# A change to a kernel

A Trainium2 kernel in raw Bass for eight cores. Each change is traced through the code before it is run; then its result is given, and at the end why.

## The inputs

From the reference program:

~~~python
D_MODEL = 1024
BATCH = 4
SEQ = 8192
DEPTH = 1
N_MEM = 256
HEAD_DIM = 64
N_ATTN_HEADS = 8
N_MEM_HEADS = 4
POOL_WINDOWS = (2, 4, 8, 16)
N_POOL_GROUPS = 4
POOL_GROUP_DIM = 64
D_ATTN = N_ATTN_HEADS * HEAD_DIM
D_POOL = N_POOL_GROUPS * POOL_GROUP_DIM
D_XMEM = N_MEM_HEADS * HEAD_DIM
D_MIX = D_ATTN + D_POOL + D_XMEM
D_IN = 3 * D_ATTN + D_POOL + D_XMEM
DILATED = ((128, 1), (512, 4), (2048, 16))
BLK = 128
D_FF = 4 * D_MODEL
EPS = 1e-6
kernel_name = 'hymba_dilated_pool_memory_layer'
def setup_inputs(seed: int = 0) -> dict:
    key = jax.random.key(seed)
    ks = jax.random.split(key, 13)
    def nrm(k, shape, fan_in):
        return jax.random.normal(k, shape, jnp.float32) * (fan_in ** -0.5)
    def gain(k, shape):
        return 1.0 + 0.1 * jax.random.normal(k, shape, jnp.float32)
    return {
        'x': jax.random.normal(ks[0], (BATCH, SEQ, D_MODEL), jnp.float32),
        'mem': jax.random.normal(ks[1], (BATCH, N_MEM, D_MODEL), jnp.float32),
        'g_mix': gain(ks[2], (DEPTH, D_MODEL)),
        'w_in': nrm(ks[3], (DEPTH, D_MODEL, D_IN), D_MODEL),
        'g_mem': gain(ks[4], (DEPTH, D_MODEL)),
        'w_mem_kv': nrm(ks[5], (DEPTH, D_MODEL, 2 * D_XMEM), D_MODEL),
        'w_pool': nrm(ks[6], (DEPTH, N_POOL_GROUPS, POOL_GROUP_DIM, POOL_GROUP_DIM), POOL_GROUP_DIM),
        'pool_scale': gain(ks[7], (DEPTH, D_POOL)),
        'w_out': nrm(ks[8], (DEPTH, D_MIX, D_MODEL), D_MIX),
        'g_ffn': gain(ks[9], (DEPTH, D_MODEL)),
        'w_ff1': nrm(ks[10], (DEPTH, D_MODEL, D_FF), D_MODEL),
        'w_ff2': nrm(ks[11], (DEPTH, D_FF, D_MODEL), D_FF),
        'g_final': gain(ks[12], (D_MODEL,)),
    }
~~~

## The kernel

This version passes the check below. Parts that the changes do not touch are left out, as marked.

~~~python
import numpy as np
from contextlib import ExitStack
import concourse.bass as bass
import concourse.mybir as mybir
from concourse.bass_utils import run_bass_kernel_spmd
F32 = mybir.dt.float32
BF16 = mybir.dt.bfloat16
AF = mybir.ActivationFunctionType
ALU = mybir.AluOpType
D = 1024
SEQ = 8192
NB = 4
TOK = 512
NHALO = 4
NOWN = 8
EPS = 1e-6
NRING = 3
KSLOTS = 5
P_V, P_K, P_Q, P_UM = 0, 1, 2, 3
P_WOUT = 4
# ... lines 21 to 24 left out
G_MIX, G_FFN, G_FIN, G_MEM = 0, 1, 2, 3
class Buf:
    __slots__ = ("name", "w", "r")
    def __init__(self, name):
        self.name = name
        self.w = None
        self.r = []
class DmaSem:
    __slots__ = ("sem", "val")
    def __init__(self, sem):
        self.sem = sem
        self.val = 0
class Tracker:
    def __init__(self, nc, es):
        self.nc = nc
        self.eng = {"pe": nc.tensor, "act": nc.scalar, "dve": nc.vector,
                    "pool": nc.gpsimd, "sp": nc.sync}
        self.sem = {k: es.enter_context(nc.semaphore("sem_" + k)) for k in self.eng}
        self.cnt = {k: 0 for k in self.eng}
        self.waited = {}
        self.nwaits = 0
        self.ninst = {k: 0 for k in self.eng}
    def wait(self, e, tok):
        if tok is None:
            return
        sem, val, prod = tok
        if prod == "pe" and e == "pe":
            return
        key = (e, id(sem))
        if self.waited.get(key, 0) >= val:
            return
        self.waited[key] = val
        self.eng[e].wait_ge(sem, val)
        self.nwaits += 1
    def _pre(self, e, reads, writes):
        for b in reads:
            self.wait(e, b.w)
        for b in writes:
            self.wait(e, b.w)
            for t in b.r:
                self.wait(e, t)
# ... lines 66 to 71 left out
    def op(self, e, fn, reads=(), writes=(), mark=True):
        self._pre(e, reads, writes)
        ins = fn()
        self.ninst[e] += 1
        if mark:
            self.cnt[e] += 1
            ins.then_inc(self.sem[e], 1)
            tok = (self.sem[e], self.cnt[e], e)
        else:
            tok = (self.sem[e], self.cnt[e] + 1, e)
        self._post(tok, reads, writes)
        return tok
    def dma(self, e, dsem, out, in_, reads=(), writes=(), **kw):
        self._pre(e, reads, writes)
        ins = self.eng[e].dma_start(out=out, in_=in_, **kw)
        self.ninst[e] += 1
        dsem.val += 16
        ins.then_inc(dsem.sem, 16)
        tok = (dsem.sem, dsem.val, "dma")
        self._post(tok, reads, writes)
        return tok
def build_nc(n_own=NOWN, races=False):
    nc = bass.Bass("TRN2", target_bir_lowering=False, **(dict(detect_race_conditions=True) if races else {}))
    NT = NHALO + n_own
    def din(name, shape, dtype=F32):
        return nc.dram_tensor(name, shape, dtype, kind="ExternalInput").ap()
    xh = din("xh", [NHALO + NOWN, 128, 8, TOK])
# ... lines 99 to 101 left out
    gcol = din("gcol", [128, 4, 8])
# ... lines 103 to 105 left out
    csm = din("csm", [128, 8])
    cpc = din("cpc", [128, 2, 16])
    outd = nc.dram_tensor("out", [NOWN, 128, 8, TOK], F32, kind="ExternalOutput").ap()
    sc = nc.dram_tensor("wscratch", [NPIECES, 128, 4096], BF16).ap()
    vs = nc.dram_tensor("vscratch", [2, TOK, 768], BF16).ap()
    with ExitStack() as es:
        T = Tracker(nc, es)
        def sb(name, shape, dtype):
            return es.enter_context(nc.sbuf_tensor(name, shape, dtype))
        def psum(name, shape, dtype):
            return es.enter_context(nc.psum_tensor(name, shape, dtype))
        def dsem(name):
            return DmaSem(es.enter_context(nc.semaphore(name)))
        def bufs(name, n):
            return [Buf(f"{name}{i}") for i in range(n)]
        ring = [sb(f"ring{i}", [128, 4096], BF16) for i in range(NRING)]
        b_ring = bufs("ring", NRING)
        ring_sem = [dsem(f"ringsem{i}") for i in range(NRING)]
        cast_sem = [dsem(f"castsem{i}") for i in range(NRING)]
        wb_sem = [dsem(f"wbsem{i}") for i in range(NRING)]
        KT = sb("KT", [128, 4, KSLOTS * TOK], BF16)
        b_KT = bufs("KT", KSLOTS)
        Vd1 = sb("Vd1", [128, 5, 4 * 192], BF16)
        b_Vd1 = bufs("Vd1_", 5)
        Vd4 = sb("Vd4", [128, KSLOTS, 4, 4 * 192], BF16)
        b_Vd4 = bufs("Vd4_", KSLOTS)
# ... lines 132 to 135 left out
        U = sb("U", [128, 2, 16 + TOK], F32)
        b_U = Buf("U")
# ... lines 138 to 140 left out
        b_dT = Buf("dT")
        yT = sb("yT", [128, 8, TOK], BF16)
        b_yT = bufs("yT", 8)
# ... lines 144 to 146 left out
        X = [sb(f"X{i}", [128, 8, TOK], F32) for i in range(2)]
        b_X = [bufs(f"X{i}_", 8) for i in range(2)]
        x_sem = {q: [[dsem(f"xsem_{q}{i}_{h}") for h in range(2)] for i in range(3)] for q in ("sp", "pool")}
        out_sem = [[dsem(f"osem{i}_{h}") for h in range(2)] for i in range(2)]
# ... lines 151 to 158 left out
        def xbuf(j):
            return (1, 0, 2, 1, 0, 1)[j] if j <= NHALO + 1 else (j + 1) % 2
        NPB = 4
        Pbuf = [sb(f"P{i}", [128, 2, TOK], BF16) for i in range(NPB)]
        b_P = bufs("P", NPB)
        den = sb("den", [128, TOK], F32)
        val = sb("val", [128, TOK], F32)
        b_den, b_val = bufs("den", 2), bufs("val", 2)
        sq = [sb(f"sq{i}", [128, TOK], F32) for i in range(2)]
        b_sq = bufs("sq", 2)
        acc = [sb(f"acc{i}", [128, TOK], F32) for i in range(2)]
# ... lines 170 to 176 stand in the diff
        wpool = sb("wpool", [128, 2, 128], BF16)
        b_wp = Buf("wpool")
        gc = sb("gc", [128, 4, 8], F32)
        csm_t = sb("csm_t", [128, 8], F32)
        cpc_t = sb("cpc_t", [128, 2, 16], F32)
        b_g = Buf("g")
        ones = sb("ones", [128, 128], F32)
        b_ones = Buf("ones")
        mm = [psum(f"mm{i}", [128, 512], F32) for i in range(2)]
        b_mm = bufs("mm", 2)
        scb = [psum(f"sc{i}", [128, 2, 512], F32) for i in range(2)]
# ... lines 188 to 194 stand in the diff
        vsr_sem = {q: [dsem(f"vsr_{q}{i}") for i in range(2)] for q in ("sp", "pool")}
        vsr1_sem = dsem("vsrnat")
# ... lines 197 to 205 stand in the diff
        T.op("dve", lambda: nc.vector.memset(U[:], 0.0), writes=[b_U])
        T.op("dve", lambda: nc.vector.memset(vmA[:], 1.0), writes=[b_vm])
        def load_x(q, i, src):
            for h in range(2):
                T.dma(q, x_sem[q][i][h], X[i][:, 4 * h:4 * h + 4, :], src[:, 4 * h:4 * h + 4, :],
                      writes=b_X[i][4 * h:4 * h + 4])
        def cast_piece(q_, dsem_, dst, b_dst, idx, wb=None):
            T.dma("pool", dsem_, dst, wall[idx], writes=b_dst)
# ... lines 214 to 219 left out
        q_sem, kvm_sem, mem_sem, c_sem = dsem("qsem"), dsem("kvmsem"), dsem("memsem"), dsem("csem")
        qwb_sem = dsem("qwbsem")
        memf = yT[:].rearrange("p a t -> p (a t)").bitcast(F32).rearrange("p (k t) -> p k t", k=8)
        SLOT = {P_V: 0, P_UM: 1, P_K: 2}
        def load_w(pi):
            T.dma("pool", cast_sem[SLOT[pi]], ring[SLOT[pi]][:], wall[pi], writes=[b_ring[SLOT[pi]]])
        xq_sem = [[dsem(f"xq{i}_{h}") for h in range(4)] for i in range(2)]
        vq_sem, kq_sem = [dsem(f"stv{i}") for i in range(4)], [dsem(f"stk{i}") for i in range(4)]
# ... lines 228 to 231 left out
        st_V = [(flat[:, 0:1024], b_Vd4[3:4]), (flat[:, 1024:2048], b_Vd4[3:5]), (flat[:, 2048:3072], b_Vd4[4:5]),
                (y_st[:, 0:1024], b_yT[0:4])]
        st_K = [(y_st[:, 1024:2048], b_yT[4:8]), (e16_st[:, 0:1024], [b_E16]), (e16_st[:, 1024:2048], [b_E16]),
                (e1_st[:, 0:1024], [b_E])]
        b_stV, b_stK = bufs("stV", 4), bufs("stK", 4)
        b_wq = {P_V: bufs("wqV", 4), P_K: bufs("wqK", 4)}
        def load_quarters(i, src):
            for h in range(4):
                T.dma("sp", xq_sem[i][h], X[i][:, 2 * h:2 * h + 2, :], src[:, 2 * h:2 * h + 2, :],
                      writes=b_X[i][2 * h:2 * h + 2])
        def stage_w(pi, st_, b_st, sems):
            for h in range(4):
                T.dma("sp", sems[h], st_[h][0], wall[pi][:, 1024 * h:1024 * h + 1024], writes=[b_st[h]])
        def cast_w(pi, st_, b_st, h, e):
            out = ring[SLOT[pi]][:, 1024 * h:1024 * h + 1024]
            if e == "act":
                tok = T.op("act", lambda: nc.scalar.copy(out=out, in_=st_[h][0]), reads=[b_st[h]], writes=[b_wq[pi][h]])
            else:
                tok = T.op("dve", lambda: nc.vector.tensor_copy(out=out, in_=st_[h][0]), reads=[b_st[h]],
                           writes=[b_wq[pi][h]])
            for b_ in st_[h][1]:
                b_.r = b_.r + [tok]
            b_ring[SLOT[pi]].w = tok
        def prefill4(s_):
# ... lines 256 to 277 stand in the diff
        def load_q():
            T.dma("pool", q_sem, aT_lo, wall[P_Q], writes=b_aT[0:8] + b_X[2])
        def const_loads():
            T.dma("pool", c_sem, wpool[:], cwpool, writes=[b_wp])
            T.dma("pool", c_sem, E1[:], cE1, writes=[b_E])
            T.dma("pool", c_sem, E16[:], cE16, writes=[b_E16])
            b_wp.w = b_E.w = b_E16.w
        def write_back(pi):
            if pi == P_Q:
                T.dma("sp", qwb_sem, sc[pi], aT_lo, reads=b_aT[0:8], writes=[b_scp[pi]])
            else:
                s_ = SLOT[pi]
                T.dma("sp", wb_sem[s_], sc[pi], ring[s_][:], reads=[b_ring[s_]], writes=[b_scp[pi]])
# ... lines 291 to 303 left out
        def ring_issue():
# ... lines 305 to 309 left out
            if idx in done:
                T.dma("sp", ring_sem[s], ring[s][:], sc[idx], reads=[b_scp[idx]], writes=[b_ring[s]])
                return
            T.dma("pool", cast_sem[s], ring[s][:], wall[idx], writes=[b_ring[s]])
            if turn.get(idx, 0) == j - NHALO:
                done.add(idx)
                T.dma("sp", wb_sem[s], sc[idx], ring[s][:], reads=[b_ring[s]], writes=[b_scp[idx]])
# ... lines 317 to 325 left out
        def next_mm():
            i = cnt["mm"] % 2
            cnt["mm"] += 1
            return mm[i], b_mm[i]
        def mm_ops(out_ap, b_out, trip, lo=0, hi=None):
            n = len(trip)
            hi = n if hi is None else hi
            for i in range(lo, hi):
                l, r, rd = trip[i]
                T.op("pe", lambda: nc.tensor.matmul(out_ap, lhsT=l, rhs=r, start=(i == 0), stop=(i == n - 1)),
                     reads=rd, writes=[b_out], mark=(i == n - 1))
        def evac(e, out, in_, reads, writes):
            if e == "act":
                T.op("act", lambda: nc.scalar.copy(out=out, in_=in_), reads=reads, writes=writes)
            else:
                T.op("dve", lambda: nc.vector.tensor_copy(out=out, in_=in_), reads=reads, writes=writes)
        class LN:
# ... lines 343 to 349 stand in the diff
                cnt["sq"] += 1
                s_, bs_ = self.sq[i][0][:, 0:self.n], self.sq[i][1]
                T.op("act", lambda: nc.scalar.activation(out=s_, in_=self.x3[:, k, :], func=AF.Square),
                     reads=[self.b_x[k]], writes=[bs_])
                if k == 0:
# ... lines 355 to 363 left out
            def stat(self):
                m_, bm_ = next_mm()
                mm_ops(m_[:, 0:self.n], bm_, [(ones[:], self.acc, [b_ones] + self.b_acc)])
                self.rstd(m_, bm_)
            def rstd(self, m_, bm_):
                T.op("act", lambda: nc.scalar.activation(out=self.acc, in_=m_[:, 0:self.n], func=AF.Ln, bias=EPS),
                     reads=[bm_], writes=self.b_acc)
                T.op("act", lambda: nc.scalar.activation(out=self.acc, in_=self.acc, func=AF.Exp, scale=-0.5),
                     reads=self.b_acc, writes=self.b_acc)
            def gain(self, k, in_place=False):
                g_ = gc[:, self.gi, k:k + 1]
# ... lines 375 to 385 stand in the diff
                     reads=self.b_acc, writes=[self.b_x[k]])
            def norm(self, k):
# ... lines 388 to 394 stand in the diff
            return hT, b_hT
        def stage_A(j):
            h3, bh = hbuf(j)
# ... lines 398 to 404 stand in the diff
            slot = j % KSLOTS
            groups = []
            st = {}
            def take(name, pi):
                if j <= NHALO + 1 and pi == P_Q:
                    st[name] = (aT_lo.rearrange("p (k c) -> p k c", k=8), b_aT[0:8])
                elif j <= NHALO + 1:
                    s = SLOT[pi]
                    st[name] = (ring[s][:].rearrange("p (k c) -> p k c", k=8), [b_ring[s]])
                else:
                    piece, b_ = ring_take(pi)
                    st[name] = (piece[:].rearrange("p (k c) -> p k c", k=8), [b_])
            def sweep(trips, outs, q):
                for k in (2 * q, 2 * q + 1):
# ... lines 419 to 437 stand in the diff
                        take("u", P_UM)
                    pk, bp = st["u"]
                    sweep([[(pk[:, k, ol * 128:(ol + 1) * 128], h3[:, k, :], bp + [bh[k]]) for k in range(8)]
                           for ol in range(4)], SC_EARLY, q)
                    if q == 3:
                        for ol in range(4):
                            fevac(P_UM, ol, *SC_EARLY[ol])
# ... lines 445 to 456 left out
                def f():
                    for h_ in hs:
                        h_()
                return f
            def vhalves(b, last):
                def one():
                    if b == 0:
                        take("v", P_V)
                    pk, bp = st["v"]
                    return ([(h_tok(b, k), pk[:, k, :], bp + [bh[k]]) for k in range(8)],)
# ... lines 467 to 473 stand in the diff
                    dst, bd = vt[:, b, :], [b_vt[b]]
                    bd[0].r = bd[0].r + [t_ for a_ in b_aT[8:16] for t_ in a_.r]
                else:
# ... lines 477 to 488 stand in the diff
                if last:
                    if j > NHALO:
                        ring_issue()
                    if NHALO - 1 <= j <= NHALO:
                        read_v()
            def read_v():
                for t_ in toks:
                    T.wait(vq, t_)
                T.dma(vq, vsr_sem[vq][j % 2], Vd4[:, slot, :, :].rearrange("p r e -> p (r e)"),
                      vs[j % 2].rearrange("(c r) e -> c (r e)", r=4), reads=[b_vs[j % 2]], writes=[b_Vd4[slot]])
                if j == NHALO + 1:
                    for a_ in b_aT[8:16]:
                        a_.r = a_.r + toks
                    T.dma(vq, vsr1_sem, Vd1[:, 0:4, :], vs[j % 2].rearrange("(b p) e -> p b e", p=128),
                          reads=[b_vs[j % 2]], writes=b_Vd1[0:4])
            toks = []
            vq = "sp" if j <= NHALO + 1 else "pool"
            def fhalves(name, pi, ol, last):
                def one():
                    if name not in st:
                        take(name, pi)
                    pk, bp = st[name]
                    return ([(pk[:, k, ol * 128:(ol + 1) * 128], h3[:, k, :], bp + [bh[k]]) for k in range(8)],)
                def out(m_, bm_):
                    fevac(pi, ol, m_[:], bm_)
                    if last and own and not (j == NHALO or (j == NHALO + 1 and pi == P_Q)):
                        ring_issue()
# ... lines 516 to 531 stand in the diff
                elif pi == P_Q:
                    evac("act", Q[:, ol, :].rearrange("p (r c) -> p r c", r=4),
                         m_.rearrange("p (c r) -> p r c", r=4), [bm_], [b_Q[ol]])
                elif ol < 2:
                    evac("act" if j == NHALO else "dve", U[:, ol, 16:16 + TOK], m_, [bm_], [b_U])
# ... lines 537 to 543 stand in the diff
                under += [h_ for ol in range(4) for h_ in fhalves("k", P_K, ol, ol == 3)]
                under += [h_ for ol in range(2) for h_ in fhalves("q", P_Q, ol, False)]
                return under, [fgroup("q", P_Q, ol, ol == 3) for ol in range(2, 4)], read_v
# ... lines 547 to 559 stand in the diff
            for mp in range(2):
                for kc in range(2):
                    batches.append(dict(
                        qk=[(0, 4, kmT[:, mp, kc * 128:(kc + 1) * 128], QM[:, mp, :])], qk_reads=[b_km, b_QM[mp]],
                        mask=None, pv=[(0, 4, vmA[:, kc, :], None)], v0=mp * 192, pv_reads=[b_vm],
# ... lines 565 to 594 left out
        def front(bt):
            si, pi = cnt["sc"] % 2, cnt["P"] % NPB
            cnt["sc"] += 1
            cnt["P"] += 1
            s_, bs_, P_, bP_ = scb[si], b_sc[si], Pbuf[pi], b_P[pi]
# ... lines 600 to 619 left out
        def back(bt):
            P_, bP_ = bt["P"]
            n = len(bt["pv"])
            for hh in range(2):
                v0 = bt["v0"] + 64 * hh
                for i, (sec, ns, l, oo) in enumerate(bt["pv"]):
# ... lines 626 to 631 left out
                    elif oo is not None:
                        o_ = o_[:, 128 * oo[1]:128 * oo[1] + 128]
# ... lines 634 to 639 left out
            ch = bt["post"]
# ... lines 641 to 650 left out
        def pool_steps(j):
# ... lines 652 to 656 left out
            def add(out, in0, in1, rd, wr):
                ops.append(lambda: T.op("dve", lambda: nc.vector.tensor_tensor(out=out, in0=in0, in1=in1, op=ALU.add),
                                        reads=rd, writes=wr))
            for ch in range(2):
# ... lines 661 to 676 left out
                for s_, bs_, p0 in halves:
                    ops.append(lambda s_=s_, bs_=bs_, p0=p0, ch=ch, Uc=Uc, inv=inv: T.op(
                        "dve", lambda: nc.vector.scalar_tensor_tensor(
                            out=dT[p0:p0 + 64, ch, :].rearrange("p (r c) -> p r c", r=4),
# ... lines 681 to 687 stand in the diff
                cnt["sc"] += 1
                for ch in range(2):
                    mm_ops(s_[:, ch, :], bs_, [(wpool[:, ch, :], dT[:, ch, :], [b_wp, b_dT])])
# ... lines 691 to 697 stand in the diff
            T.op("dve", lambda: nc.vector.tensor_copy(out=U[:, :, 0:16], in_=U[:, :, TOK:TOK + 16]),
                 reads=[b_U], writes=[b_U])
        KORD = [6, 7, 4, 5, 0, 1, 2, 3]
        def stage_I(j):
            xi, bxi = X[j % 2], b_X[j % 2]
            st = {}
            def group(d):
                def f():
                    if d % 4 == 0:
                        piece, b_ = ring_take(P_WOUT + d // 4)
                        st["p"] = (piece[:].rearrange("p (k c) -> p k c", k=8), b_)
                    pk, bp = st["p"]
                    m_, bm_ = next_mm()
                    c0 = (d % 4) * 128
                    mm_ops(m_[:], bm_, [(pk[:, k, c0:c0 + 128], yT[:, k, :], [bp, b_yT[k]]) for k in KORD])
                    T.op("dve", lambda: nc.vector.tensor_tensor(out=xi[:, d, :], in0=xi[:, d, :], in1=m_[:], op=ALU.add),
                         reads=[bm_], writes=[bxi[d]])
                    if d % 4 == 3:
                        ring_issue()
                return f
            return [group(d) for d in range(8)]
        def load_last():
            dst = hT[:].rearrange("p a t -> p (a t)")
            if P_FF2 + 7 in done:
                T.dma("sp", last_sem[0], dst, sc[P_FF2 + 7], reads=[b_scp[P_FF2 + 7]], writes=b_hT)
            else:
                T.dma("pool", kvm_sem, dst, wall[P_FF2 + 7], writes=b_hT)
        PARTS = [(0, 256), (256, 384), (384, 512)]
        b_last = [bufs(f"last{i}_", 8) for i in range(len(PARTS))]
        def stage_K(j, late=None, parts=None):
            xi, bxi = X[j % 2], b_X[j % 2]
            groups = []
            st = {}
# ... lines 731 to 738 left out
            def ff1(f_):
                def f():
                    release()
                    if f_ % 4 == 0:
                        piece, b_ = ring_take(P_FF1 + f_ // 4)
# ... lines 744 to 813 left out
        def store(j, h):
            i = j % 2
            T.dma("pool", out_sem[i][h], outd[j - NHALO][:, 4 * h:4 * h + 4, :], X[i][:, 4 * h:4 * h + 4, :],
                  reads=b_X[i][4 * h:4 * h + 4])
        def run(groups, side):
            side = sorted(side, key=lambda t: t[0])
            p = 0
            for s, g in enumerate(groups):
                while p < len(side) and side[p][0] <= s:
                    side[p][1]()
                    p += 1
                g()
            while p < len(side):
                side[p][1]()
                p += 1
# ... lines 829 to 866 left out
        def mem_groups():
            pk = aT_hi.rearrange("p (k c) -> p k c", k=8)
# ... lines 869 to 873 left out
            ln = LN(memf, b_yT, G_MEM, MemOut(), b_mT, (val, b_val), n=256, early=True)
# ... lines 875 to 879 left out
            def vgroup(kc):
                m_, bm_ = next_mm()
                mm_ops(m_[:, 0:256], bm_, [(mT[k][:, kc * 128:(kc + 1) * 128], pk[:, k, 256:512], b_aT[8:16] + [b_mT[k]])
                                           for k in range(8)])
                evac("dve", vmA[:, kc, :].rearrange("p (c s d) -> p c s d", c=2, s=3)[:, :, 0::2, :],
                     m_[:, 0:256].rearrange("p (c s d) -> p c s d", c=2, s=2), [bm_], [b_vm])
            return ln, [lambda: kgroup(0), lambda: kgroup(1), lambda: vgroup(0), lambda: vgroup(1)]
        lns = [stage_A(j) for j in range(NHALO + 2)]
        def squares(ln, at, d, lo=0, hi=8):
# ... lines 889 to 967 stand in the diff
        side = [(8, lambda: [T.wait("sp", (T.sem["pe"], T.cnt["pe"], "pe"))]
                 + [write_back(p_) for p_ in (P_V, P_K, P_UM, P_Q)])]
        side += ln_side(mln, 0, 0.3, 4, 4.2, 0.3)
        if two:
            side += ln_side(lns[j + 1], 7, 0.5, 15.8, 16, 0.5)
        pst = pool_steps(j)
        side += [(5.5 + 0.6 * i_, f) for i_, f in enumerate(pst[:-1])] + [(16.5, pst[-1])]
        run(stage_B(j)[0] + mg, side)
# ... lines 976 to 981 stand in the diff
        else:
            for _ in range(3):
                ring_issue()
            att_over(j, [])
            tail = []
        fin = None
        last_sem = [dsem(f"lastsem{k}") for k in range(8)]
        for j in range(NHALO, NT):
            last = j + 1 == NT
# ... lines 991 to 993 left out
            groups = stage_I(j) + (tail if first else [] if last else nb[0])
# ... lines 995 to 997 left out
            if last:
                side = [(d + 1.2, lambda d=d: ln2.gain(d)) for d in range(8)]
                side += [(d + 1.5, lambda d=d: ln2.square(d)) for d in range(8)]
            else:
                side = [(d + 2, lambda d=d: ln2.square(d)) for d in range(8)]
# ... lines 1003 to 1012 left out
            side = [] if last else [(50 + 2 * d + 0.5, lambda d=d: fin.square(d)) for d in range(8)]
# ... lines 1014 to 1021 left out
            if last:
# ... lines 1023 to 1030 left out
                for i, (lo, hi) in enumerate(PARTS):
# ... lines 1032 to 1036 left out
                    def put(n_, k, i=i, lo=lo, hi=hi):
                        T.dma("sp" if n_ % 2 == 0 or i + 1 < len(PARTS) else "act", last_sem[k], outd[n_own - 1][:, k, lo:hi], xl[:, k, lo:hi],
# ... lines 1039 to 1058 left out
        for d_ in last_sem:
            nc.sync.wait_ge(d_.sem, d_.val)
        for i in range(2):
            for h in range(2):
                nc.sync.wait_ge(out_sem[i][h].sem, out_sem[i][h].val)
        for d_ in wb_sem + [qwb_sem]:
            nc.sync.wait_ge(d_.sem, d_.val)
# ... lines 1066 to 1104 left out
    gcol = np.stack([f(g).reshape(8, 128).T for g in (g_mix[0], g_ffn[0], g_final, g_mem[0])], axis=1)
# ... lines 1106 to 1120 left out
    for ch in range(2):
# ... lines 1122 to 1128 left out
    for core in range(8):
        b, half = core // 2, core % 2
        xh = np.zeros(((NHALO + NOWN) * TOK, D), np.float32)
# ... lines 1132 to 1135 left out
        csm = np.zeros((128, 8), np.float32)
        csm[:, 0] = float(half)
        cpc = np.ones((128, 2, 16), np.float32)
        for ch in range(2):
# ... lines 1140 to 1147 left out
        m.update(xh=_feature_major(xh, False), xr=_feature_major(xh[NHALO * TOK:], True),
                 memd=np.ascontiguousarray(mem[b].reshape(256, 8, 128).transpose(2, 1, 0)), csm=csm, cpc=cpc)
# ... lines 1150 to 1160 left out
    for core in range(8):
# ... lines 1162 to 1164 left out
~~~

## The check

Each version is built for the chip and then run in the instruction-level simulator with its race detector on. The run must end, and the outputs must be finite and agree with the reference within bounds. A version can fail by a data race, a semaphore race, a deadlock, NaN or inf, wrong values, a read of memory that it has not written, or a refusal by the build. The simulator fills memory that was never written with NaN and refuses most reads of bytes that still belong to an earlier tile.

## Change 1, to the kernel above

~~~diff
--- before.py
+++ after.py
@@ -170,7 +170,8 @@
         b_acc = bufs("acc", 2)
         ACC = [(acc[i], [b_acc[i]]) for i in range(2)]
         SQ = [(sq[i], b_sq[i]) for i in range(2)]
-        SQ_EARLY = SQ + [(Pbuf[i][:].rearrange("p h t -> p (h t)").bitcast(F32), b_P[i]) for i in range(2)]
+        SQ_HALO = SQ + [(Pbuf[i][:].rearrange("p h t -> p (h t)").bitcast(F32), b_P[i]) for i in range(NPB)]
+        SQ_EARLY = SQ_HALO[0:4]
         kmT = sb("kmT", [128, 2, 256], BF16)
         vmA = sb("vmA", [128, 2, 2 * 192], BF16)
         b_km, b_vm = Buf("km"), Buf("vm")
@@ -188,7 +189,14 @@
         b_sc = bufs("sc", 2)
         ob = [psum(f"ob{i}", [128, 512], F32) for i in range(2)]
         b_ob = bufs("ob", 2)
-        SC_EARLY = [(scb[i // 2][:, i % 2, :], b_sc[i // 2]) for i in range(4)]
+        b_half = bufs("schalf", 4)
+        SC_EARLY = [(scb[i // 2][:, i % 2, :], b_half[i]) for i in range(4)]
+        def join_halves():
+            for i in range(2):
+                for b_ in b_half[2 * i:2 * i + 2]:
+                    b_sc[i].r = b_sc[i].r + [t_ for t_ in [b_.w] + b_.r if t_ is not None]
+        colr = [sb(f"colr{i}", [128, 4], F32) for i in range(2)]
+        b_colr = bufs("colr", 2)
         b_scp = bufs("scp", NPIECES)
         b_vs = bufs("vs", 2)
         vsw_sem = {q: [dsem(f"vsw_{q}{i}") for i in range(4)] for q in ("sp", "pool")}
@@ -197,9 +205,9 @@
         hv_col = csm_t[:, 0:1]
         cnt = dict(mm=0, sq=0, sc=0, P=0, rt=0)
         g_sem = dsem("gsem")
-        for t_, d_ in ((gc, gcol), (csm_t, csm), (cpc_t, cpc)):
-            T.dma("act", g_sem, t_[:], d_)
-        b_g.w = (g_sem.sem, g_sem.val, "dma")
+        b_gc, b_csm = Buf("gc"), Buf("csm")
+        T.dma("act", dsem("gcsem"), gc[:], gcol, writes=[b_gc])
+        T.dma("act", dsem("csmsem"), csm_t[:], csm, writes=[b_csm])
         T.op("dve", lambda: nc.vector.memset(ones[:], 1.0 / D), writes=[b_ones])
         T.op("act", lambda: nc.scalar.activation(out=sq[0][:, 0:1], in_=ones[:, 0:1], func=AF.Square),
              reads=[b_ones], writes=[b_sq[0]])
@@ -256,22 +264,22 @@
             for r in range(4):
                 T.op("pool", lambda: nc.gpsimd.tensor_copy(
                     out=Vd4[:, s_, r, :].rearrange("p (c s d) -> p c s d", c=4, s=3)[:, :, 1, :],
-                    in_=hv_col.unsqueeze(1).to_broadcast([128, 4, 64])), reads=[b_g], writes=[b_Vd4[s_]])
+                    in_=hv_col.unsqueeze(1).to_broadcast([128, 4, 64])), reads=[b_csm], writes=[b_pre])
+        b_pre = Buf("prefill")
         load_quarters(xbuf(0), xh[0])
+        stage_w(P_K, st_K, b_stK, kq_sem)
         stage_w(P_V, st_V, b_stV, vq_sem)
         load_quarters(xbuf(1), xh[1])
-        stage_w(P_K, st_K, b_stK, kq_sem)
         load_x("sp", xbuf(2), xh[2])
-        prefill4(0)
-        T.wait("pool", b_stK[1].w)
-        load_w(P_UM)
-        prefill4(1)
-        prefill4(2)
+        T.dma("sp", g_sem, cpc_t[:], cpc)
+        b_g.w = (g_sem.sem, g_sem.val, "dma")
+        for i in range(3):
+            prefill4(i)
         for b in range(4):
             g = (4 * (NHALO - 1) + b) % 5
             T.op("pool", lambda: nc.gpsimd.tensor_copy(
                 out=Vd1[:, g, :].rearrange("p (c s d) -> p c s d", c=4, s=3)[:, :, 1, :],
-                in_=hv_col.unsqueeze(1).to_broadcast([128, 4, 64])), reads=[b_g], writes=[b_Vd1[g]])
+                in_=hv_col.unsqueeze(1).to_broadcast([128, 4, 64])), reads=[b_csm], writes=[b_pre])
         def mem_loads():
             T.dma("pool", mem_sem, memf, memd, writes=b_yT)
             T.dma("pool", kvm_sem, aT_hi, wall[P_KVM], writes=b_aT[8:16] + b_X[2])
@@ -343,7 +351,7 @@
             def __init__(self, x3, b_x, gi, out3, b_out, acc_, n=TOK, early=False):
                 self.x3, self.b_x, self.gi, self.out3, self.b_out, self.n = x3, b_x, gi, out3, b_out, n
                 self.acc, self.b_acc = acc_[0][:, 0:n], acc_[1]
-                self.sq = SQ_EARLY if early else SQ
+                self.sq = SQ_HALO if early == "halo" else SQ_EARLY if early else SQ
                 self.first = None
             def square(self, k):
                 i = cnt["sq"] % len(self.sq)
@@ -375,11 +383,11 @@
                 out, b_ = (self.x3, self.b_x) if in_place else (self.out3, self.b_out)
                 if in_place or k % 2 == 0:
                     T.op("act", lambda: nc.scalar.activation(out=out[:, k, :], in_=self.x3[:, k, :], func=AF.Copy, scale=g_),
-                         reads=[self.b_x[k], b_g], writes=[b_[k]])
+                         reads=[self.b_x[k], b_gc], writes=[b_[k]])
                 else:
                     T.op("dve", lambda: nc.vector.tensor_scalar(out=out[:, k, :], in0=self.x3[:, k, :], scalar1=g_,
                                                                 scalar2=None, op0=ALU.mult),
-                         reads=[self.b_x[k], b_g], writes=[b_[k]])
+                         reads=[self.b_x[k], b_gc], writes=[b_[k]])
             def scale(self, k):
                 e = "pool" if k in (2, 4, 7) else "dve"
                 T.op(e, lambda: T.eng[e].tensor_tensor(out=self.x3[:, k, :], in0=self.x3[:, k, :], in1=self.acc, op=ALU.mult),
@@ -388,7 +396,7 @@
                 T.op("dve", lambda: nc.vector.scalar_tensor_tensor(
                     out=self.out3[:, k, :], in0=self.x3[:, k, :], scalar=gc[:, self.gi, k:k + 1], in1=self.acc,
                     op0=ALU.mult, op1=ALU.mult),
-                    reads=[self.b_x[k], b_g] + self.b_acc, writes=[self.b_out[k]])
+                    reads=[self.b_x[k], b_gc] + self.b_acc, writes=[self.b_out[k]])
         def hbuf(j):
             if j <= NHALO + 1 and j % 2 == 1:
                 return h2T, b_h2T
@@ -398,7 +406,7 @@
             i = xbuf(j)
             if j > NHALO + 1:
                 return LN(X[i], b_X[i], G_MIX, h3, bh, ACC[0])
-            return LN(X[i], b_X[i], G_MIX, h3, bh, ACC[j % 2], early=True)
+            return LN(X[i], b_X[i], G_MIX, h3, bh, ACC[j % 2], early="halo" if j <= NHALO else True)
         def stage_B(j):
             own = j >= NHALO
             h3, bh = hbuf(j)
@@ -419,19 +427,7 @@
                     for trip, (o_, bo_) in zip(trips, outs):
                         mm_ops(o_, bo_, trip, k, k + 1)
             def h_tok(b, k):
-                if j < NHALO - 1:
-                    return h3[:, k, :].rearrange("p (a s) -> p a s", s=4)[:, :, b]
                 return h3[:, k, b * 128:(b + 1) * 128]
-            def vsweep(q):
-                def f():
-                    if q == 0:
-                        take("v", P_V)
-                    pk, bp = st["v"]
-                    sweep([[(h_tok(b, k), pk[:, k, :], ([b_wq[P_V][k // 2]] if j == 0 else bp) + [bh[k]])
-                            for k in range(8)] for b in range(4)], SC_EARLY, q)
-                return f
-            def vsweep_out(b, e="act"):
-                vevac(b, b == 3, *SC_EARLY[b], e=e)
             def usweep(q):
                 def f():
                     if q == 0:
@@ -467,7 +463,7 @@
                 return halves(one, lambda m_, bm_: vevac(b, last, m_[:], bm_))
             def vgroup(b, last):
                 return both(vhalves(b, last))
-            def vevac(b, last, m_, bm_, e="act"):
+            def vevac(b, last, m_, bm_, col=None):
                 if j < NHALO - 1:
                     dst, bd = Vd4[:, slot, b, :], [b_Vd4[slot]]
                 elif j == NHALO + 1:
@@ -477,12 +473,18 @@
                     g = (4 * j + b) % 5
                     dst, bd = Vd1[:, g, :], [b_Vd1[g]]
                 d4 = dst.rearrange("p (c s d) -> p c s d", c=4, s=3)
-                evac("dve" if j == NHALO + 1 else e, d4[:, :, 0::2, :],
-                     m_.rearrange("p (c s d) -> p c s d", c=4, s=2), [bm_], bd)
+                m4 = m_.rearrange("p (c s d) -> p c s d", c=4, s=2)
+                if col is not None:
+                    c_, bc_ = col
+                    T.op("act", lambda: nc.scalar.activation(out=d4[:, :, 0::2, :], in_=m4, func=AF.Copy,
+                                                             scale=c_[:, b:b + 1]), reads=[bm_, bc_], writes=bd)
+                else:
+                    evac("dve" if j == NHALO + 1 else "act", d4[:, :, 0::2, :], m4, [bm_], bd)
                 if NHALO <= j <= NHALO + 1:
                     T.op("dve", lambda: nc.vector.memset(d4[:, :, 1, :], 1.0), writes=bd)
                 if j >= NHALO - 1:
                     w_ = vsw_sem[vq][b]
+                    T.wait(vq, b_pre.w)
                     T.dma(vq, w_, vs[j % 2][b * 128:(b + 1) * 128, :], dst,
                           reads=bd, writes=[b_vs[j % 2]] if b == 0 else [])
                     toks.append((w_.sem, w_.val, "dma"))
@@ -516,16 +518,6 @@
                 return halves(one, out)
             def fgroup(name, pi, ol, last):
                 return both(fhalves(name, pi, ol, last))
-            def margin(ol):
-                def f():
-                    if ol == 0:
-                        take("u", P_UM)
-                    pk, bp = st["u"]
-                    m_, bm_ = next_mm()
-                    mm_ops(m_[:, 0:16], bm_, [(pk[:, k, ol * 128:(ol + 1) * 128], h3[:, k, TOK - 16:TOK], bp + [bh[k]])
-                                              for k in range(8)])
-                    evac("dve", U[:, ol, 0:16], m_[:, 0:16], [bm_], [b_U])
-                return f
             def fevac(pi, ol, m_, bm_):
                 if pi == P_K:
                     evac("dve" if j > NHALO else "act", KT[:, ol, slot * TOK:(slot + 1) * TOK], m_, [bm_], [b_KT[slot]])
@@ -537,7 +529,9 @@
                 else:
                     evac("dve" if j == NHALO + 1 else "act", QM[:, ol - 2, :].rearrange("p (r c) -> p r c", r=4),
                          m_.rearrange("p (c r) -> p r c", r=4), [bm_], [b_QM[ol - 2]])
-            groups += [vsweep(q) for q in range(4)] if j < NHALO else [vgroup(b, b == 3) for b in range(4)]
+            if j < NHALO:
+                return vevac
+            groups += [vgroup(b, b == 3) for b in range(4)]
             if j == NHALO + 1:
                 under = [h_ for b in range(4) for h_ in vhalves(b, b == 3)]
                 under += [h_ for ol in range(4) for h_ in fhalves("u", P_UM, ol, ol == 3)]
@@ -547,13 +541,76 @@
             if j == NHALO:
                 groups = [usweep(q) for q in range(4)] + groups
             groups += [fgroup("k", P_K, ol, ol == 3) for ol in range(4)]
-            if own:
-                groups += [fgroup("q", P_Q, ol, ol == 3) for ol in range(4)]
-                if j > NHALO:
-                    groups += [fgroup("u", P_UM, ol, ol == 3) for ol in range(4)]
-            elif j == NHALO - 1:
-                groups += [margin(ol) for ol in range(2)]
-            return groups, (vsweep_out if j < NHALO else read_v)
+            groups += [fgroup("q", P_Q, ol, ol == 3) for ol in range(4)]
+            if j > NHALO:
+                groups += [fgroup("u", P_UM, ol, ol == 3) for ol in range(4)]
+            return groups, read_v
+        class Halo:
+            def __init__(self, j):
+                self.j, self.ln = j, lns[j]
+                self.h3, self.bh = hbuf(j)
+                self.vevac = stage_B(j)
+                self.vb = [(ob[0][:], b_ob[0]), (ob[1][:], b_ob[1]), (mm[1][:], b_mm[1]), (mm[0][:], b_mm[0])]
+                self.col = (colr[j % 2], b_colr[j % 2])
+            def chunk(self, k):
+                if self.j < NHALO:
+                    self.ln.gain(k)
+                self.ln.square(k)
+            def w(self, pi, k):
+                s_ = SLOT[pi]
+                return (ring[s_][:].rearrange("p (k c) -> p k c", k=8)[:, k, :],
+                        [b_wq[pi][k // 2] if self.j == 0 and pi != P_UM else b_ring[s_]])
+            def tok(self, t_, b):
+                if self.j < NHALO - 1:
+                    return t_.rearrange("p (a s) -> p a s", s=4)[:, :, b]
+                return t_[:, b * 128:(b + 1) * 128]
+            def one(self, o_, bo_, k, l, r, rd):
+                T.op("pe", lambda: nc.tensor.matmul(o_, lhsT=l, rhs=r, start=(k == 0), stop=(k == 7)),
+                     reads=rd + [self.bh[k]], writes=[bo_], mark=(k == 7))
+            def ksweep(self, q):
+                for k in (2 * q, 2 * q + 1):
+                    w_, bw = self.w(P_K, k)
+                    for ol in range(4):
+                        self.one(*SC_EARLY[ol], k, w_[:, ol * 128:(ol + 1) * 128], self.h3[:, k, :], bw)
+            def vpart(self, ks, bs):
+                for k in ks:
+                    w_, bw = self.w(P_V, k)
+                    for b in bs:
+                        self.one(*self.vb[b], k, self.tok(self.h3[:, k, :], b), w_, bw)
+            def vsweep(self, q):
+                self.vpart((2 * q, 2 * q + 1), range(3))
+            def vrest(self):
+                self.vpart(range(8), (3,))
+            def stat(self, o_, bo_):
+                mm_ops(o_, bo_, [(ones[:], self.ln.acc, [b_ones] + self.ln.b_acc)])
+                self.ln.rstd(o_, bo_)
+            def kout(self, ol):
+                o_, bo_ = SC_EARLY[ol]
+                T.op("dve", lambda: nc.vector.tensor_tensor(out=KT[:, ol, self.j * TOK:(self.j + 1) * TOK], in0=self.ln.acc,
+                                                            in1=o_, op=ALU.mult),
+                     reads=self.ln.b_acc + [bo_], writes=[b_KT[self.j]])
+            def column(self):
+                o_, bo_ = SC_EARLY[0]
+                for b in range(4):
+                    T.op("pe", lambda: nc.tensor.matmul(o_[:, b:b + 1], lhsT=self.tok(self.ln.acc, b), rhs=ones[:, 0:1],
+                                                        start=True, stop=True),
+                         reads=self.ln.b_acc + [b_ones], writes=[bo_], mark=(b == 3))
+                c_, bc_ = self.col
+                T.op("act", lambda: nc.scalar.activation(out=c_[:], in_=o_[:, 0:4], func=AF.Copy, scale=D / 128.0),
+                     reads=[bo_], writes=[bc_])
+            def vout(self, b):
+                self.vevac(b, b == 3, *self.vb[b], col=self.col)
+            def margin(self):
+                o_, bo_ = SC_EARLY[1]
+                for ol in range(2):
+                    for k in range(8):
+                        w_, bw = self.w(P_UM, k)
+                        self.one(o_[:, 16 * ol:16 * ol + 16], bo_, k, w_[:, ol * 128:(ol + 1) * 128],
+                                 self.h3[:, k, TOK - 16:TOK], bw)
+                for ol in range(2):
+                    T.op("dve", lambda: nc.vector.tensor_tensor(out=U[:, ol, 0:16], in0=self.ln.acc[:, TOK - 16:TOK],
+                                                                in1=o_[:, 16 * ol:16 * ol + 16], op=ALU.mult),
+                         reads=self.ln.b_acc + [bo_], writes=[b_U])
         def att_batches(j):
             batches = []
             cur, prv = j % KSLOTS, (j - 1) % KSLOTS
@@ -681,7 +738,7 @@
                             in0=s_[p0:p0 + 64, 16:W].rearrange("p (c r) -> p r c", r=4), scalar=inv[p0:p0 + 64, :],
                             in1=Uc[p0:p0 + 64, 16:W].rearrange("p (c r) -> p r c", r=4),
                             op0=ALU.mult, op1=ALU.subtract),
-                        reads=[bs_, b_U, b_g], writes=[b_dT]))
+                        reads=[bs_, b_U, b_csm], writes=[b_dT]))
             ops.append(u_margin)
             def maps():
                 s_, bs_ = scb[cnt["sc"] % 2], b_sc[cnt["sc"] % 2]
@@ -691,7 +748,7 @@
                 for ch in range(2):
                     T.op("act", lambda: nc.scalar.activation(out=yT[:, 4 + ch, :], in_=s_[:, ch, :], func=AF.Copy,
                                                              scale=csm_t[:, 1 + ch:2 + ch]),
-                         reads=[bs_, b_g], writes=[b_yT[4 + ch]])
+                         reads=[bs_, b_csm], writes=[b_yT[4 + ch]])
             ops.append(maps)
             return ops
         def u_margin():
@@ -889,79 +946,82 @@
             return [(at + d * (k - lo), lambda k=k: ln.square(k)) for k in range(lo, hi)]
         def norms(ln, at, d):
             return [(at + d * k, lambda k=k: ln.norm(k)) for k in range(8)]
-        ln = lns[0]
-        m_, bm_ = next_mm()
-        for h in range(4):
-            (sa, ba), (sb_, bb) = [(t_[:, 0:TOK], b_) for t_, b_ in SQ_EARLY[2 * (h % 2):2 * (h % 2) + 2]]
-            T.op("act", lambda: nc.scalar.activation(out=sa, in_=ln.x3[:, 2 * h, :], func=AF.Square),
-                 reads=[ln.b_x[2 * h]], writes=[ba])
-            if h < 3:
-                T.op("act", lambda: nc.scalar.activation(out=sb_, in_=ln.x3[:, 2 * h + 1, :], func=AF.Square),
-                     reads=[ln.b_x[2 * h + 1]], writes=[bb])
-            else:
-                T.op("dve", lambda: nc.vector.tensor_tensor(out=sb_, in0=ln.x3[:, 2 * h + 1, :],
-                                                            in1=ln.x3[:, 2 * h + 1, :], op=ALU.mult),
-                     reads=[ln.b_x[2 * h + 1]], writes=[bb])
-            T.op("dve", lambda: nc.vector.tensor_tensor(out=sa, in0=sa, in1=sb_, op=ALU.add), reads=[bb], writes=[ba])
-            T.op("pe", lambda: nc.tensor.matmul(m_[:], lhsT=ones[:], rhs=sa, start=(h == 0), stop=(h == 3)),
-                 reads=[b_ones, ba], writes=[bm_])
-        ln.rstd(m_[:], bm_)
-        cast_w(P_V, st_V, b_stV, 0, "dve")
+        H = [Halo(j) for j in range(NHALO)]
+        M0 = (mm[0][:], b_mm[0])
+        t0 = H[0]
+        for k in range(8):
+            t0.chunk(k)
+        load_x("sp", xbuf(3), xh[3])
+        for q in range(4):
+            cast_w(P_K, st_K, b_stK, q, "act")
+            if q == 3:
+                t0.stat(*M0)
+            t0.ksweep(q)
+        cast_w(P_V, st_V, b_stV, 0, "act")
         cast_w(P_V, st_V, b_stV, 1, "dve")
-        cast_w(P_V, st_V, b_stV, 2, "act")
-        cast_w(P_V, st_V, b_stV, 3, "act")
-        g0, out0 = stage_B(0)
+        for ol in range(4):
+            t0.kout(ol)
+        for q in (2, 3):
+            cast_w(P_V, st_V, b_stV, q, "act")
         for q in range(4):
-            ln.norm(2 * q)
-            ln.norm(2 * q + 1)
-            g0[q]()
-        load_x("sp", xbuf(3), xh[3])
-        ln = lns[1]
-        for k in range(8):
-            ln.square(k)
-        out0(0)
-        out0(1)
-        ln.stat()
-        out0(2)
-        out0(3, "dve")
-        g1, out1 = stage_B(1)
-        for h in range(4):
-            cast_w(P_K, st_K, b_stK, h, "act")
-        for q in range(4):
-            ln.norm(2 * q)
-            ln.norm(2 * q + 1)
-            g1[q]()
+            t0.vsweep(q)
+        H[1].chunk(0)
+        H[1].chunk(1)
+        t0.column()
+        t0.vrest()
+        for b in range(2):
+            t0.vout(b)
+        H[1].chunk(2)
+        H[1].chunk(3)
+        for b in range(2, 4):
+            t0.vout(b)
+        for k in range(4, 8):
+            H[1].chunk(k)
         load_x("sp", xbuf(4), xh[4])
-        ln = lns[2]
-        sq2 = [lambda k=k: ln.square(k) for k in range(8)]
-        for f in sq2[0:3]:
-            f()
-        for ol in range(4):
-            g0[4 + ol]()
-            for f in sq2[3 + 2 * ol:5 + 2 * ol]:
-                f()
-        g1[4]()
-        ln.stat()
-        for k in range(8):
-            ln.norm(k)
-        out1(0)
-        out1(1)
-        g1[5]()
-        out1(2)
-        out1(3)
-        g1[6]()
-        g1[7]()
-        load_q()
-        mem_loads()
-        const_loads()
-        for j in range(2, NHALO):
-            ln = lns[j + 1]
-            side = squares(ln, 0, 0.4) + [(3.3, ln.stat)] + norms(ln, 4.4, 0.3)
-            groups, v_out = stage_B(j)
-            side += [(5.01 + (b // 2), lambda b=b, v_out=v_out: v_out(b)) for b in range(4)]
-            run(groups, side)
-            if j == NHALO - 1 and n_own > 1:
-                load_x("sp", xbuf(5), xh[5])
+        T.wait("pool", b_X[xbuf(4)][7].w)
+        load_w(P_UM)
+        for j in range(1, NHALO):
+            t, nx = H[j], lns[j + 1] if j + 1 == NHALO else H[j + 1]
+            chunk = nx.square if j + 1 == NHALO else nx.chunk
+            early = 8 if j + 1 == NHALO else 4
+            if j > 1:
+                for b in range(4):
+                    H[j - 1].vout(b)
+            for k in range(2):
+                chunk(k)
+            for q in range(3):
+                t.ksweep(q)
+            t.stat(*M0)
+            t.ksweep(3)
+            for k in range(2, early):
+                chunk(k)
+            for ol in range(4):
+                t.kout(ol)
+            for q in range(2):
+                t.vsweep(q)
+            if j + 1 == NHALO:
+                o_, bo_ = SC_EARLY[2]
+                mm_ops(o_, bo_, [(ones[:], nx.acc, [b_ones] + nx.b_acc)])
+                nx.rstd(o_, bo_)
+            for q in range(2, 4):
+                t.vsweep(q)
+            for k in range(early, 8):
+                chunk(k)
+            t.column()
+            if j + 1 == NHALO:
+                t.margin()
+                for k in range(8):
+                    nx.norm(k)
+            t.vrest()
+            if j == 1:
+                load_q()
+                mem_loads()
+                const_loads()
+        if n_own > 1:
+            T.wait("sp", b_ring[SLOT[P_UM]].w)
+            load_x("sp", xbuf(5), xh[5])
+        for b in range(4):
+            H[NHALO - 1].vout(b)
         j = NHALO
         two = n_own > 1
         mln, mg = mem_groups()
@@ -976,6 +1036,8 @@
         load_x("pool", j % 2, xr[0])
         if j + 2 < NT:
             load_x("pool", (j + 1) % 2, xh[j + 2])
+        join_halves()
+        T.wait("pe", b_pre.w)
         if two:
             under, tail, read_v2 = stage_B(j + 1)
             att_over(j, under)
~~~

### Trace

1. The hunks in order.
- `SQ_HALO`: six square buffers (`sq0`, `sq1`, `Pbuf[0..3]` as fp32); `SQ_EARLY` is the first four.
- `SC_EARLY` moves from `b_sc` to `b_half[0..3]`; new `join_halves`, `colr[0..1]` of shape [128, 4].
- `gc` and `csm_t` get their own semaphores and names `b_gc`, `b_csm`; `cpc_t` keeps `g_sem` and `b_g`, now on `sp`.
- Prefills write `b_pre` in place of `b_Vd4[s_]`, `b_Vd1[g]`; K is staged before V; `load_w(P_UM)` moves later.
- `LN` takes `"halo"`; `vsweep` and `margin` go; `vevac` gains `col` and `T.wait(vq, b_pre.w)`.
- `Halo` uses `scb` halves for K, and `ob0`, `ob1`, `mm1`, `mm0` for V.
- Pool steps read `b_csm`; the prologue is rewritten; `join_halves()` and `T.wait("pe", b_pre.w)` precede `att_over`.

2. Constants. Each of `gc`, `csm_t`, `cpc_t` has one DMA on one semaphore, target 16. `gain` and `norm` read `b_gc`; prefill and `maps` read `b_csm`. `b_pre` is bound before `prefill4(i)` is called. The definition of `inv` and the reader of `cpc_t` are left out; `b_g.w` is still set.

3. Does the prefill race with `vevac`? Prefill writes `[:, :, 1, :]` (columns 64..127 of each 192); `vevac` writes `d4[:, :, 0::2, :]`. The bytes are disjoint. Slots prefilled: `Vd4` 0, 1, 2 and `Vd1` g = 12..15 mod 5 = 2, 3, 4, 0. `st_V` lies under `b_Vd4[3:5]` and `b_yT[0:4]`, so no overlap. All 16 copies chain on `b_pre`, so `b_pre.w` is pool count 16 and covers every one. The whole-row readers are the `vs` write at j = 3, behind `T.wait(vq, b_pre.w)`, and attention, behind `T.wait("pe", b_pre.w)`. At j = 4, g = 1, 2, 3, 4: the DVE `memset(d4[:, :, 1, :], 1.0)` overwrites prefilled columns of g = 2..4. The act evacuation before it waits `b_Vd1[g].r`, holding the j = 3 `vs` DMA, itself issued after the `b_pre` wait, and the memset waits that evacuation. Ordered transitively.

4. Staged weights. `cast_w(P_K, q)` precedes `t0.ksweep(q)`, which reads `b_wq[P_K][k // 2]`; columns 1024q..1024q+1023 are k = 2q, 2q+1. V casts are act, dve, act, act. For j ≥ 1 the read is `b_ring[0].w`, the act cast of quarter 3; the DVE quarter was waited on by PE in `t0.vsweep(1)`. `b_ring[2].w` is the last act K cast. `mem_loads` and `const_loads` overwrite staging under `b_yT`, `b_E16`, `b_E`, whose `.r` lists hold the cast tokens.

5. Unmarked matmul tokens. `one` marks only k = 7; an unmarked matmul records `cnt + 1`. Can a writer of `h3` pass early? Tile 0: `t0.vsweep(3)` marks b = 0, 1, 2 at k = 7. `vrest` k = 0..6 record the count reached by its own k = 7. `H[2].chunk(0)` writes `hT[0]` in trip j = 1, after `vrest`, and waits all `.r` tokens, the largest being `vrest`'s end. In `ksweep(3)` the unmarked k = 6 reads map to ol = 0, k = 7, issued after them; the Trainium skill page "PSUM — Partial Sum Buffer" states matmuls start and complete in program order. In trip j, `chunk` writes `hbuf(j+1)` while PE reads `hbuf(j)`: j = 1 reads `h2T`, writes `hT`; j = 3 reads `h2T`, `nx.norm` writes `hT`. No token names a mark emitted after its waiter.

6. Banks. `scb[i]` is [128, 2, 512] fp32, so each half is one 2 KiB bank. Bank `mm0` serves `stat` and V block 3. In trip j: `H[j-1].vout(3)` (act reads `mm0`), `t.stat` (PE waits that reader), `rstd` Ln reads it, `vrest` waits Ln. For j = 1 the `t0.vout` calls stand before the loop. `column` writes half 0 after `kout(0)` through `b_half[0]`; the next `ksweep` waits the act copy. At j = 3 the stat into half 2 follows `kout(2)`, and `margin` into half 1 follows `kout(1)`. In `margin`, two DVE reads follow all 16 matmuls, waiting the ol = 1 mark. Group ol = 1 starts after ol = 0 has finished; the same skill page states the start flag clears written-bits, not data, so columns 0..15 survive. The four `column` matmuls rest on the same rule.

7. The half/whole names. `usweep` at j = 4 uses `b_half`. `maps` at side position 16.5 writes `scb[0]` under `b_sc[0]` (`cnt["sc"]` = 0 by the printed increments) before `join_halves()`. Is the last use of halves 0, 1 ordered? Those are the `U` evacuations on act at j = 4, writing `b_U`. `maps` reads `b_dT`, written by DVE ops that read `b_U`, hence waited those evacuations. Ordered. Halves 2, 3 (`QM` evacuations) are next written in `att_over`, after `join_halves`, which adds their tokens to `b_sc[1].r`.

8. `acc` and squares. `ACC[j % 2]`: trip 1 begins `H[2].chunk(0)` into `acc0` after `t0.column()`. Trip 2 begins `H[3]` into `acc1` after `H[1].column()`. Trip 3 squares tile 4 into `acc0` with `early = 8`, all eight before its stat. Tile j's eight chunks end in trip j−1, before `t.stat`. The accumulate lines are left out; they hold `self.first` for k = 0, and k = 0, 1 are always issued back to back, so the six-deep rotation cannot reuse that buffer. `Pbuf[2..3]` carry `b_P`, which `front` also uses.

9. X buffers. `xbuf` = 1, 0, 2, 1, 0, 1. `load_x(xbuf(3))` follows all `t0.chunk`; `load_x(xbuf(4))` follows all `H[1].chunk`; `load_x(xbuf(5))` follows `H[3]`'s chunks, finished in trip 2. `load_q` and `mem_loads` write `b_X[2]` at the end of trip 1, after `chunk(4..7)` of tile 2. `load_w(P_UM)` waits the `xh[4]` load, which depends only on earlier-emitted work; `margin` reads `b_ring[1]` after it. No cycle.

10. Values. `gain` writes x·g without rstd. K is feature-major: `acc` (rstd per token column, equal on all partitions) times PSUM is right. `column`: out[m] = Σ over 128 partitions of rstd[tok m]/1024 = rstd/8; scale `D / 128.0` = 8 restores it. `tok` slices `acc` and `h3` alike: stride 4 for j = 0..2, blocks for j = 3. `vout(b)` scales by `c_[:, b]`. `colr[j % 2]`: `H[2].column` rewrites `colr0` after `t0.vout`; `H[1].vout` reads `colr1` at the start of trip 2, before `H[3].column`. Zero halo rows give 0 × finite rstd. `KT` slot j equals `j % 5`.

11. Legality and space. `kout` and `margin` have one PSUM input on DVE. The column matmul is fp32 on both sides, as `stat` is, with M = 128, N = 1, element-aligned output; on a one-column fp32 output the Trainium skill gives no prohibition, and the builder's own checks are unseen. `colr` adds 2 × 16 bytes per partition; the total cannot be formed. Two semaphores are added; the printed count is under 100 against the 256 on the core, of which some are reserved.

12. Weighing. No printed line yields a certain fault. The riskiest new accesses are the prefilled columns under `b_pre`, closed by `T.wait(vq, b_pre.w)` and `T.wait("pe", b_pre.w)`, and `maps` writing `scb[0]` before `join_halves()`, closed by its read of `b_dT`. Residual risk lies in a missed ordering in left-out lines, then a build refusal of the one-column matmul. The forecast is a pass.

Verdict before the run: it passes the check (chance of passing: 66 in 100).

### Result

The version passed the check. It also gave the right result on a Trainium2 chip.

## Why change 1 passed

A near version failed with a data race:

~~~text
RaceCondition: Single-core race (core 0)
READ(Vd1) without proper synchronization with prior op WRITE(Vd1) which is Pool instruction #20, but this READ is only synchronized with Pool instructions through #19. The current op is SDMA packets on HWDGE queue of SP (qSPDynamicHW) engines 0,1,2,3,4,5,6,7,8,9,10,11,12,13,14,15 (#28 on engine 0).
Prior Instruction I-100 :  PL TensorCopy out=[dt.bfloat16@Vd1_set+64:[[3840, 128], [192, 4], [1, 64]]] in=[dt.float32@csm_t_set:[[8, 128], [0, 4], [0, 64]]]  update:S[sem_pool]++1
[cut]
~~~

From that version to this one:

~~~diff
--- before.py
+++ after.py
@@ -485,4 +485,5 @@
                 if j >= NHALO - 1:
                     w_ = vsw_sem[vq][b]
+                    T.wait(vq, b_pre.w)
                     T.dma(vq, w_, vs[j % 2][b * 128:(b + 1) * 128, :], dst,
                           reads=bd, writes=[b_vs[j % 2]] if b == 0 else [])
~~~

The prefill copies used to write under `b_Vd1[g]`, so every later reader of that name waited on them. The change moves them to `b_pre`. The `vs` write in `vevac` reads the whole row `Vd1[:, g, :]` with `reads=bd` only, so it no longer sees the copies into `[:, :, 1, :]`. The tracker's rule, from the code: a wait arises only from a `Buf` an access names, or from an explicit `T.wait`.

`T.wait(vq, b_pre.w)` restores the order. `b_pre.w` is the last of 3 × 4 + 4 = 16 chained copies, and for j = 3 `vq` is `"sp"`.

The near version lacks that line. Its message shows an SP-queue DMA reading `Vd1` unordered against `I-100`, a Pool `TensorCopy` from `csm_t` at offset 64 with no slot offset, hence g = 0. With g = (12 + b) % 5 = 2, 3, 4, 0, that is b = 3, the final copy. The reader is likely the j = 3, b = 3 write to `vs`. The read was synchronized "through #19" and the copy is #20, so only the last copy was uncovered. If that DMA ran ahead of the copy, it could carry stale columns into `vs`.

The trace in hindsight. The trace reached the right cause. Step 3 decided it: it listed the `vs` write at j = 3 as a whole-row reader of the prefilled columns and closed it with `T.wait(vq, b_pre.w)`, the line whose absence raced. 

Among the steps resting on left-out lines: 2 (`inv`, the reader of `cpc_t`), 3 (`_post`, attention's reads), 7 (`cnt["sc"]` and the place of `att_over`), 8 (the accumulate lines and `self.first`), 11 (builder checks, space total).

The result settles step 11's doubts: the one-column fp32 matmul and `colr` build, and the chip run gave right values. The detector raised no race in the left-out lines.

To carry over. When writes to part of a tile move from the tile's tracking name to a new one, list every access that covers those bytes under the old name, whole-row DMA reads included. Each must be ordered after the new name's last write to those bytes, for instance by a wait on its own issuing engine or by following an access that already waited, as the j = 4 memset does in step 3.
